# A change to a kernel

A Trainium2 kernel in Tile. Each change is traced through the code before it is run; then its result is given, and at the end why.

## The inputs

From the reference program:

~~~python
D_MODEL = 1024
BATCH = 1
SEQ = 512
DEPTH = 2
GRID_W = 64
CTX_LEN = 256
EPS = 1e-6
F_GROUPS = 4
F_GROUP_DIM = D_MODEL // 16
F_WIDTH = F_GROUPS * F_GROUP_DIM
M_HEADS = 4
M_HEAD_DIM = 3 * D_MODEL // 32
M_WIDTH = M_HEADS * M_HEAD_DIM
M_CHUNK = 64
K_CONV = 5
A_HEADS = 4
A_NOPE = 64
A_ROPE = 32
A_V = 3 * D_MODEL // 32
A_WIDTH = A_HEADS * A_V
Q_LORA = D_MODEL // 4
KV_LORA = D_MODEL // 8
Q_BLOCK = 128
ROPE_THETA = 10000.0
MLP_HIDDEN = 4 * D_MODEL
IN_WIDTHS = (F_WIDTH, M_WIDTH, M_WIDTH, M_WIDTH, M_WIDTH, 4 * M_HEADS, Q_LORA, KV_LORA, A_ROPE)
IN_WIDTH = F_WIDTH + 4 * M_WIDTH + 4 * M_HEADS + Q_LORA + KV_LORA + A_ROPE
MIX_WIDTH = F_WIDTH + M_WIDTH + A_WIDTH
HEAD_DIM = 64
A_Q_HEADS = 8
A_KV_HEADS = 2
B_GROUPS = ((128, 1), (512, 4), (2048, 16))
B_HEADS = 4
N_B = len(B_GROUPS)
D_FF = 4 * D_MODEL
A_Q_W = A_Q_HEADS * HEAD_DIM
A_KV_W = A_KV_HEADS * HEAD_DIM
B_W = B_HEADS * HEAD_DIM
IN_W = sum(IN_SIZES)
_drawn_inputs = setup_inputs
def setup_inputs(seed=0):
    out = dict(first_inputs(seed))
    for name, value in second_inputs(seed + 1).items():
        if name != "x":
            out[name + "_2"] = value
    return out
def setup_inputs(seed=0):
    import zlib
    import numpy as np
    out = dict(_drawn_inputs(seed))
    spreads = {}
    factors = {'g_norm1': 8.0,
     'g_norm2': 4.667,
     'g_mlstm': 8.0,
     'g_q_norm': 8.0,
     'g_kv_norm': 8.0,
     'g_final': 3.007,
     'g_mix_2': 4.308,
     'q_norm_a_2': 8.0,
     'k_norm_a_2': 8.0,
     'q_norm_b_2': 8.0,
     'k_norm_b_2': 8.0}
    for name, (base, spread) in spreads.items():
        noise = np.random.default_rng([zlib.crc32(name.encode()), seed]).standard_normal(out[name].shape)
        drawn = base * np.exp(spread * noise) if base else spread * noise
        out[name] = __import__('jax').numpy.asarray(drawn.astype(out[name].dtype))
    for name, factor in factors.items():
        out[name] = (out[name] * factor).astype(out[name].dtype)
    return out
~~~

## The kernel

This version passes the check below. Parts that the changes do not touch are left out, as marked.

~~~python
from contextlib import ExitStack
import numpy as np
import concourse.bacc as bacc
import concourse.bass as bass
import concourse.tile as tile
from concourse import mybir
from concourse.bass_utils import run_bass_kernel_spmd
F32 = mybir.dt.float32
F32R = mybir.dt.float32r
BF16 = mybir.dt.bfloat16
AF = mybir.ActivationFunctionType
ALU = mybir.AluOpType
# ... lines 13 to 19 left out
HALVES = (slice(0, 256), slice(256, 512))
TAPS = None
class Cols:
    def __init__(self):
        self.parts, self.at, self.n = [], {}, 0
    def add(self, name, a):
        a = np.asarray(a)
        assert a.shape[0] == 128 and a.ndim == 2, (name, a.shape)
        self.at[name] = (self.n, a.shape[1])
        self.parts.append(a)
        self.n += a.shape[1]
    def array(self):
        return np.ascontiguousarray(np.concatenate(self.parts, axis=1))
def feature_cols(v):
    return np.asarray(v).reshape(-1, 128).T
def units(w):
    k, m = w.shape
    return np.ascontiguousarray(w.reshape(k // 128, 128, m // 128, 128).transpose(2, 1, 0, 3))
# ... lines 38 to 43 stand in the diff
        credit += nb / na
        while credit >= 1:
            credit -= 1
            if next(b, None) is None:
                credit = -1e9
        yield True
    for _ in b:
        yield True
class Stream:
    def __init__(self, name, n, v, x, t):
        self.name, self.n, self.v, self.x, self.t = name, n, v, x, t
        self.sums, self.wsums, self.h, self.r = {}, {}, [], {}
class Kernel:
    def __init__(self, nc, tc, st, d, at):
        self.nc, self.tc, self.d, self.at = nc, tc, d, at
        pool = lambda name, bufs, **k: st.enter_context(tc.tile_pool(name=name, bufs=bufs, **k))
        self.const = pool("const", 1)
        self.xp = pool("xp", 1)
        self.wp = pool("wp", 2)
        self.main = pool("main", 1)
        self.bank, self.rotate = "pm", False
        self.bg, self.rounds_done, self.pace, self.credit = iter(()), 0, 0, 0
        self.ps = pool("ps", 2, space=bass.MemoryType.PSUM)
        self.dram = pool("dram", 1, space=bass.MemoryType.DRAM)
        self.n_split = self.n_project = 0
    def col(self, name, i=0, n=1, rows=slice(0, 128)):
        o, m = self.at[name]
        assert i + n <= m
        return self.cols[rows, o + i:o + i + n]
    def psum(self, tag, shape):
        return self.ps.tile(shape, F32, tag=tag, name=tag, bufs=2)
    def new(self, tag, shape, name, dt=F32):
        if tag in MAIN:
            return self.main.tile(list(shape), dt, tag=tag, name=name, bufs=MAIN[tag])
        return self.pool.tile(list(shape), dt, tag=tag, name=name, bufs=self.bufs[tag])
    def tap(self, name, ap):
        if TAPS is not None:
            t = self.nc.dram_tensor("tap_" + name, list(ap.shape), F32, kind="ExternalOutput").ap()
            self.nc.sync.dma_start(out=t, in_=ap.bitcast(F32) if ap.dtype == F32R else ap)
    def split(self, hi, lo, src, eng=None):
        nc = self.nc
        nc.scalar.copy(out=hi, in_=src)
        (eng or nc.vector).tensor_tensor(out=lo, in0=src, in1=hi.bitcast(F32), op=ALU.subtract)
    def weights(self, src, nk, nm=128, dve=False, extra=None):
        nc = self.nc
        raw = self.wp.tile([128, nk, nm], F32, tag="raw", name="raw", bufs=3)
        nc.sync.dma_start(out=raw, in_=src)
        if extra:
            hi, lo = (self.new(extra, [128, nk, nm], "w3", F32R) for _ in range(2))
        else:
            hi = self.wp.tile([128, nk, nm], F32R, tag="whi", name="whi", bufs=2)
            lo = self.wp.tile([128, nk, nm], F32R, tag="wlo", name="wlo", bufs=2)
        self.split(hi, lo, raw, nc.vector if dve else nc.gpsimd)
        return hi, lo
    def mm3(self, out, w, xs, ks=None, wide=False):
        nc = self.nc
        hi, lo = w
        n, wide = len(xs), wide or out.shape[-1] > 256
        for i, (xh, xl) in enumerate(xs):
            k = ks[i] if ks else i
            nc.tensor.matmul(out, hi[:, k], xh, start=i == 0, stop=False)
            nc.tensor.matmul(out, hi[:, k], xl, start=False, stop=False)
            if wide:
                nc.tensor.matmul(out, lo[:, k], xh, start=False, stop=i == n - 1)
        if not wide:
            for i, (xh, xl) in enumerate(xs):
                nc.tensor.matmul(out, lo[:, ks[i] if ks else i], xh, start=False, stop=i == n - 1)
# ... lines 111 to 132 left out
    def load_consts(self):
# ... lines 134 to 145 left out
        self.ones = c.tile([128, 128], F32, name="ones")
# ... lines 147 to 175 left out
    def gemv_now(self, r, src, out, tag, start, stop):
        nc = self.nc
        for k in range(8):
            if tag == "raw":
                t = self.wp.tile([128, 4, 256], F32, tag="raw", name="g4", bufs=3)
                nc.sync.dma_start(out=t, in_=src[r, k].rearrange("p (q c) -> p q c", q=4))
                g = [t[:, q] for q in range(4)]
            else:
                g = []
                for e in range(2):
                    t = self.wp.tile([128, 512], F32, tag=("g", "ga")[e], name="g", bufs=2)
                    nc.sync.dma_start(out=t, in_=src[r, k][:, 512 * e:512 * e + 512])
# ... lines 188 to 192 left out
    def gemvs_now(self, mod, rounds, src, bias):
        ps = self.psum("p2", [128, 4, 256])
        for i, r in enumerate(rounds):
            yield from self.gemv_now(r, src, ps[:, i], "gc", i % 2 == 0, i % 2 == 1)
            if i % 2:
                for j in (i - 1, i):
                    self.mod_cols(mod, ps[:, j], bias, 8 * rounds[j], 2, 2)
    def gemv_later(self, mod, r, src, bias, vs):
        nc = self.nc
        for hf in range(2):
            acc = [self.wp.tile([128, 512], F32, tag="ga", name="ga", bufs=2) for _ in vs]
            for k in range(8):
                g = self.wp.tile([128, 512], F32, tag="g", name="g", bufs=2)
                nc.sync.dma_start(out=g, in_=src[r, k][:, 512 * hf:512 * hf + 512])
                for a, v in zip(acc, vs):
                    sk = self.svec[:, 8 * v + k:8 * v + k + 1]
                    if k == 0:
                        nc.vector.tensor_scalar(out=a, in0=g, scalar1=sk, scalar2=None, op0=ALU.mult)
                    else:
                        nc.vector.scalar_tensor_tensor(out=a, in0=g, scalar=sk, in1=a, op0=ALU.mult, op1=ALU.add)
                yield True
            ps = self.psum("pt", [128, 128])
            for q in range(4):
                for j, a in enumerate(acc):
                    nc.tensor.matmul(ps[32 * q:32 * q + 32], self.hot[:, j], a[:, 128 * q:128 * q + 128],
                                     start=j == 0, stop=j == len(acc) - 1, tile_position=(0, 32 * q))
            self.mod_cols(mod, ps, bias, 8 * r + 4 * hf, 1, len(vs))
        self.rounds_done += 1
    def later(self, rounds):
        for a in rounds:
            yield from self.gemv_later(*a)
    def tick(self):
        self.credit += self.pace
        while self.credit >= 1:
            self.credit -= 1
            next(self.bg, None)
    def until(self, n):
        while self.rounds_done < n:
            next(self.bg)
    def gain(self, name, g, sc):
        a = self.const.tile([128, 8], F32, name=name)
# ... lines 234 to 263 stand in the diff
        r = s.r[weighted]
        self.rsqrt(r[:, H], ps, 1.0 / 1024, t, EPS * EPS if weighted else EPS)
# ... lines 266 to 273 stand in the diff
            t = self.new("h", [128, 2, 512], "h", F32R)
        elif "hc" in self.bufs:
            t = self.new("hc", [128, 2, 256], "h", F32R)
        else:
            if k % 2 == 0:
                s.two = self.new("h", [128, 2, 2, 256], "h", F32R)
            t = s.two[:, k % 2]
        return t[:, 0], t[:, 1]
    def norm_mod(self, s, a, sh, r=None, classes=False):
        r = self.norm_r(s) if r is None else r
        s.h = []
        for k in range(8):
            s.h.append(self.h_tile(s, k))
            self.mod_block(s, k, a, sh, r, slice(0, s.n), classes)
            yield True
    def mod_block(self, s, k, a, sh, r, H, classes=False):
# ... lines 290 to 309 stand in the diff
                    two = self.psum("p2", [128, 2, 512])
# ... lines 311 to 318 stand in the diff
            self.residual(s, m0 + i, ps, ga, H)
            norm(s, m0 + i, H=H)
            if m0 + i == 7 and H.start == 0:
                hook()
    def project(self, src, xs, n, nk=8):
        self.n_project += 1
        w = self.weights(src, nk, dve=self.dve_split(), extra="w3" if self.rotate and self.n_project % 3 == 0 else None)
        ps = self.psum(self.bank, [128, n])
        self.mm3(ps, w, xs)
        self.tick()
        return ps
    def dve_split(self):
        self.n_split += 1
        return self.split_every and self.n_split % self.split_every == 0
    def residual(self, s, m, ps, ga, H=slice(None), classes=False):
# ... lines 334 to 346 stand in the diff
                if head and c == 0 and i < SKEWED:
# ... lines 348 to 362 stand in the diff
                for m in range(8 - SKEWED if hook and last else 8):
                    w = self.weights(down[8 * c + m], 8, dve=self.dve_split())
                    for s, hs, ga in (turn,) if last else zip(ss, hid, gas):
                        ps = self.psum("pm", [128, s.n])
                        self.mm3(ps, w, hs)
                        self.residual(s, m, ps, ga, classes=classes and c == 0)
# ... lines 369 to 378 stand in the diff
        two = self.new("Wc", [128, 2, s.n], "hid", F32R)
        return two[:, 0], two[:, 1]
    def relu2(self, s, ps, out):
        nc, n = self.nc, ps.shape[-1]
        hi, lo = out
        r = self.new(s.t, [128, n], "relu")
# ... lines 385 to 390 stand in the diff
        nc, d = self.nc, self.d
        def get(name, dt=F32):
            t = pool.tile(list(d[name].shape), dt, name=name)
            nc.sync.dma_start(out=t, in_=d[name])
            return t
        self.identb = get("identb", BF16)
        self.tri = get("tri", BF16)
        self.rep = get("rep")
# ... lines 399 to 403 left out
        nc.vector.tensor_tensor(out=self.sel2, in0=self.ident[:, 0:64], in1=self.ident[:, 64:128], op=ALU.add)
    def rms_small(self, s, ps_list, gains, scale, split_tag):
        nc, n = self.nc, s.n
        raws, sqs = [], []
        for ps in ps_list:
            raw = self.new(s.t, [128, n], "raw_s")
            nc.scalar.copy(out=raw, in_=ps)
            sq = self.new(s.t, [128, n], "sq_s")
            nc.vector.tensor_tensor(out=sq, in0=raw, in1=raw, op=ALU.mult)
            raws.append(raw)
            sqs.append(sq)
        pm = self.psum("pt", [128, n])
        for i, sq in enumerate(sqs):
            nc.tensor.matmul(pm, self.ones, sq, start=i == 0, stop=i == len(sqs) - 1)
        t = self.new(s.t, [128, n], "r_s")
        self.rsqrt(t, pm, scale, self.new(s.t, [128, n], "v_s"))
        out = []
        for raw, g in zip(raws, gains):
            nc.vector.scalar_tensor_tensor(out=raw, in0=raw, scalar=g, in1=t, op0=ALU.mult, op1=ALU.mult)
            hi = self.new(split_tag, [128, n], "lat", F32R)
            lo = self.new(split_tag, [128, n], "lat", F32R)
            self.split(hi, lo, raw)
            out.append((hi, lo))
        return out
    def latents(self, s, l, full, ctx, o):
        nc, d, n, hs = self.nc, self.d, s.n, s.h
        src = d["w1_in"][l]
        keep = ctx is None
        nk = n if keep else n + 256
        R = slice(64, 96)
        ps = self.project(src[0], hs, n)
        G = self.new("r3", [16, nk], "G")
        nc.scalar.activation(out=G[:, 0:n], in_=ps[0:16], func=AF.Identity, bias=self.col(f"bg{l}", 0, 1, slice(0, 16)))
        kr = self.new(s.t, [128, n], "kr")
        if keep:
            nc.scalar.copy(out=kr[R], in_=ps[R])
        else:
            self.rope(kr[R], ps[R], self.rope1[R, 0, :], self.rope1[R, 1, :], SWAP8, n, R)
        if not keep:
# ... lines 443 to 449 stand in the diff
            nc.sync.dma_start(out=kt[64:96, 0:n], in_=kr[R])
            kA.append(kt)
        yield True
        if full:
            pq = [self.project(src[2], hs, n)]
            yield True
            pq.append(self.project(src[3], hs, n))
            gq = self.const.tile([128, 2], F32, name=f"gq{l}{s.name}")
            nc.vector.tensor_scalar(out=gq, in0=self.col(f"gq{l}", 0, 2), scalar1=96.0 ** -0.5, scalar2=None, op0=ALU.mult)
            o["q"] = self.rms_small(s, pq, [gq[:, i:i + 1] for i in range(2)], 1.0 / 256, "W")
            yield True
        o.update(G=G, kA=kA)
    def first_projections(self, s, l, full, ctx, o):
        nc, d, n = self.nc, self.d, s.n
        nb = n // 128
        keep = ctx is None
        kA, lat = o["kA"], o["kv"]
        wkv = self.weights(d["w1_ukv"][l], 1, 640)
        for i in range(2):
            ps = self.psum("pm", [128, n])
            self.mm3(ps, [w[:, :, 128 * i:128 * i + 128] for w in wkv], lat)
# ... lines 471 to 475 left out
        for b in range(nb):
            ps = self.psum("pm", [128, 384])
            B = slice(128 * b, 128 * b + 128)
# ... lines 479 to 483 left out
            VA.append(v)
        yield True
        o["VA"] = VA
        if keep:
            s.kept = {"G": self.dram.tile([16, n], F32, name=f"kG{l}"), "kA": self.dram.tile([4, 96, n], F32, name=f"kkA{l}"),
                      "VA": self.dram.tile([nb, 128, 384], F32, name=f"kVA{l}"), "VM": self.dram.tile([nb, 128, 384], F32, name=f"kVM{l}")}
            nc.sync.dma_start(out=s.kept["G"], in_=o["G"])
            for h in range(4):
                nc.sync.dma_start(out=s.kept["kA"][h], in_=kA[h])
            for b in range(nb):
                nc.sync.dma_start(out=s.kept["VA"][b], in_=VA[b])
# ... lines 495 to 520 left out
    def rope(self, out, ps, cos, sin, swap, n, rows):
        nc = self.nc
        sh = self.new("t", [128, n], "rope_s")
# ... lines 524 to 545 left out
        for H, ps in pieces:
# ... lines 547 to 552 left out
    def conv_projections(self, s, l, full, o):
        n = s.n
        o["qk"] = qk = self.dram.tile([768, n], F32, name=f"qk{l}{s.name}")
        for b in range(6) if full else range(3, 6):
            ps = self.project(self.d["w1_in"][l][4 + b], s.h, n)
            self.conv_silu(s, l, b, ps, qk[128 * b:128 * b + 128])
            yield True
    def value_projections(self, s, l, ctx, o):
        nc, n = self.nc, s.n
        VM = [self.new("V", [128, 384], "VM") for _ in range(n // 128)]
        for i in range(3):
            self.token_major(s, [(slice(0, n), self.project(self.d["w1_in"][l][10 + i], s.h, n))], [v[:, 128 * i:128 * i + 128] for v in VM])
            yield True
        if ctx is None:
            s.kept["kM"] = o["qk"]
            for b in range(n // 128):
                nc.sync.dma_start(out=s.kept["VM"][b], in_=VM[b])
        else:
            for b in range(2):
                v = self.new("V", [128, 384], "VM")
                nc.sync.dma_start(out=v, in_=ctx["VM"][b])
                VM.append(v)
        o["VM"] = VM
    def out_gates(self, s, l, o):
        nc, n, hs = self.nc, s.n, s.h
# ... lines 578 to 584 left out
    def put_y(self, s, ys, i, src, tokens=slice(None)):
# ... lines 586 to 592 left out
    def fourier(self, s, l, ys):
        nc, d, n, hs = self.nc, self.d, s.n, s.h
# ... lines 595 to 602 left out
        V = []
# ... lines 604 to 627 left out
    def mla(self, s, o, ya):
# ... lines 629 to 633 left out
        for half in range(n // 256):
# ... lines 635 to 657 left out
            acc = [self.psum("pt", [128, 2, 256]), self.psum("pt", [128, 1, 256])]
# ... lines 659 to 665 left out
            H = slice(256 * half, 256 * half + 256)
# ... lines 667 to 680 left out
    def gate_rows(self, s, l, G):
# ... lines 682 to 702 left out
        for dr in range(2):
            P = slice(32 * dr, 32 * dr + 32)
            im = ic = 0.0
            for a, e in segs:
# ... lines 707 to 709 left out
                last = e - 1 if dr == 0 else a
# ... lines 711 to 722 left out
        for dr in range(2):
            pm = self.psum("pt", [128, n])
# ... lines 725 to 729 left out
    def mlstm(self, s, l, o, ctx, rows_cc, ys):
# ... lines 731 to 747 left out
        acc, late = {}, iter(())
# ... lines 749 to 788 left out
        for Q in range(nq):
# ... lines 790 to 793 left out
            for p in order:
                dirs = [dr for dr in range(2) if p in sets[dr]]
                W = {}
# ... lines 797 to 804 left out
    def mlstm_out(self, s, l, o, Q, acc, negm, ys):
        nc = self.nc
        cQ = slice(256 * Q, 256 * Q + 256)
        H = {}
        for dr in range(2):
# ... lines 810 to 818 left out
            for j, w in ((0, 2), (2, 1)):
                nc.vector.tensor_tensor(out=H[dr][:, j:j + w], in0=a[:, j:j + w], in1=rec.to_broadcast([128, w, 256]), op=ALU.mult)
        yield True
        H0, sq = H[0], H[1]
        nc.gpsimd.tensor_tensor(out=H0, in0=H0, in1=sq, op=ALU.add)
        nc.scalar.activation(out=sq, in_=H0, func=AF.Square)
        pr = self.psum("pt", [128, 256])
        for j in range(3):
            nc.tensor.matmul(pr, self.bd32, sq[:, j], start=j == 0, stop=j == 2)
        r = self.new("ta", [128, 256], "hr")
        self.rsqrt(r, pr, 1.0 / 96, self.new("ta", [128, 256], "hv"))
        for j in range(3):
            nc.vector.scalar_tensor_tensor(out=sq[:, j], in0=H0[:, j], scalar=self.col(f"gm{l}", j), in1=r, op0=ALU.mult, op1=ALU.mult)
            nc.gpsimd.tensor_tensor(out=sq[:, j], in0=sq[:, j], in1=o["so"][j][:, cQ], op=ALU.mult)
            self.put_y(s, ys, 2 + j, sq[:, j], cQ)
        yield True
    def mixers1(self, s, l, ctx, tail=iter(()), o=None, out=None):
        o, ya, ys = {} if o is None else o, [], [None] * 8
        drain(self.latents(s, l, True, ctx, o))
        def projections():
            if "qk" not in o:
                yield from self.conv_projections(s, l, True, o)
            yield from self.value_projections(s, l, ctx, o)
            yield from self.out_gates(s, l, o)
            if s.name == "x":
                yield from self.fourier(s, l, ys)
        steps = (3 if "qk" in o else 9) + 3 + (5 if s.name == "x" else 0)
        fill = projections()
        for _ in range(SPACER):
            next(fill)
        rc = self.gate_rows(s, l, o["G"])
        drain(self.first_projections(s, l, True, ctx, o))
        rec = self.mlstm(s, l, o, ctx, rc, ys)
        if s.name == "x":
            drain(weave(fill, self.mla(s, o, ya), steps - SPACER, 10))
        else:
            drain(weave(fill, self.mla(s, o, ya), steps - SPACER, 5))
            for _ in self.bg:
                pass
        self.bank = "pm"
        def rest():
            if s.name == "c":
                yield from self.fourier(s, l, ys)
            for j in range(3):
# ... lines 863 to 887 stand in the diff
        ys = []
        for i in range(8):
            t = self.new("t", [128, s.n], "yc")
            self.nc.sync.dma_start(out=t, in_=s.y[i])
            two = self.new("W", [128, 2, s.n], "yc", F32R)
            self.split(two[:, 0], two[:, 1], t)
            ys.append((two[:, 0], two[:, 1]))
        return ys
    def load_consts2(self, pool):
        nc, d = self.nc, self.d
        def get(name, dt=F32):
            t = pool.tile(list(d[name].shape), dt, name=name)
# ... lines 900 to 904 left out
    def head_block(self, pieces, l, kind, tab):
        nc = self.nc
        raw = self.new("t", [128, 512], "hraw")
        sq = self.new("t", [128, 512], "hsq")
        for H, ps in pieces:
            nc.scalar.copy(out=raw[:, H], in_=ps)
            nc.scalar.activation(out=sq[:, H], in_=ps, func=AF.Square)
        pr = self.psum("pt", [128, 512])
        nc.tensor.matmul(pr, self.bd64, sq, start=True, stop=True)
# ... lines 914 to 916 left out
        nc.vector.stream_shuffle(sq, raw, SWAP16)
        nc.vector.scalar_tensor_tensor(out=sq, in0=sq, scalar=g[:, 1:2], in1=self.rope2[:, tab, 1], op0=ALU.mult, op1=ALU.mult)
        nc.vector.scalar_tensor_tensor(out=raw, in0=raw, scalar=g[:, 0:1], in1=self.rope2[:, tab, 0], op0=ALU.mult, op1=ALU.mult)
        nc.gpsimd.tensor_tensor(out=raw, in0=raw, in1=sq, op=ALU.add)
        out = self.new("qk", [128, 512], "qk2")
        nc.vector.tensor_tensor(out=out, in0=raw, in1=r, op=ALU.mult)
        return out
    def head_gains(self):
        nc = self.nc
        self.hg = self.const.tile([128, 32], F32, name="hg")
        nc.vector.tensor_copy(out=self.hg, in_=self.col("hgain", 0, 32))
        q = self.hg.rearrange("p (l t g) -> p l t g", l=2, g=4)[:, :, :, 0:2]
        nc.vector.tensor_scalar(out=q, in0=q, scalar1=0.125, scalar2=None, op0=ALU.mult)
    def gqa(self, q, k, V, outs):
        nc = self.nc
        for u in range(4):
            t = self.new("of", [128, 512], "oa")
            for half in range(2):
# ... lines 935 to 963 left out
                acc = self.psum("pt", [128, 256])
# ... lines 965 to 971 left out
    def dilated(self, u, q, k, V, outs):
        nc = self.nc
        t = self.new("of", [128, 512], "ob")
        for half in range(2):
# ... lines 976 to 1009 left out
            acc = self.psum("pt", [128, 256])
# ... lines 1011 to 1023 left out
    def mixers2(self, s, l, ga, hook, aside):
        nc, d, hs = self.nc, self.d, s.h
        src = d["w2_in"][l]
# ... lines 1027 to 1029 left out
        V = lambda i, b: vt[(4 * i + b) // 3][:, (4 * i + b) % 3]
        put = lambda i, ps: self.token_major(s, ps, [V(i, b) for b in range(4)])
        some = [[] for _ in range(SKEWED)]
        for e, H, ps in self.head(src, hs, "P"):
# ... lines 1034 to 1037 left out
        qb, kb, of = {}, {}, []
# ... lines 1039 to 1046 left out
        drain(weave(weave(dil_proj(0), aside, 9, 17), self.gqa(qa, ka, V, of), 26, 24))
        drain(weave(dil_proj(1), self.dilated(0, qb, kb, V, of), 9, 10))
# ... lines 1049 to 1059 left out
        drain(weave(self.dilated(1, qb, kb, V, of), gates_ahead(), 10, 4))
        os = []
        for i, t in enumerate(of):
            self.tap(f"o{l}{i}", t)
            hi = self.new("qk", [128, 512], "ohi", F32R)
            lo = self.new("qk", [128, 512], "olo", F32R)
# ... lines 1066 to 1068 left out
        for i in range(8):
            if i + 2 < 8:
                drain(gate(i + 2))
# ... lines 1072 to 1080 left out
            hi = self.new("W", [128, 512], "mix", F32R)
            lo = self.new("W", [128, 512], "mix", F32R)
# ... lines 1083 to 1090 left out
BUFS_C = {"tc": 8, "ta": 3, "dv": 2, "hk": 5, "hq": 5, "V": 6, "r3": 5, "cu": 2, "ya": 3, "cc": 1, "H": 2, "c1": 12, "w3": 2, "so": 3}
BUFS_X = {"ta": 3, "hk": 4, "hq": 4, "V": 10, "r3": 4, "cu": 1, "ya": 3, "cc": 1, "H": 2, "c1": 8}
BUFS_M = {"hc": 8, "Wc": 8, "tc": 8, "r3": 1, "hk": 4, "V": 4, "cu": 2, "ct": 8}
BUFS_MLP = {"w3": 2, "nt": 8}
BUFS_B = {"qk": 12, "of": 6, "V": 10, "P": 3, "c1": 12}
def context(K, pool, bufs):
    K.pool, K.bufs = pool, bufs
    ct = [K.new("ct" if "ct" in bufs else "W", [128, 256], f"ct{k}") for k in range(8)]
    for k in range(8):
        K.nc.sync.dma_start(out=ct[k], in_=K.d["ctx"][k])
    return Stream("c", 256, 1, ct, "tc")
def build(nc, tc, d, at, out):
    with ExitStack() as st:
        K = Kernel(nc, tc, st, d, at)
        K.split_every = 0
# ... lines 1106 to 1109 left out
        mod1 = [K.new_mod(f"mod1{l}", 2) for l in range(2)]
        mod2 = [K.new_mod(f"mod2{l}", 1) for l in range(2)]
        rounds = [(mod1[1], r, d["w1_mod"][1], "bmod1", (0, 1) if r < 2 else (0,)) for r in range(6)]
        rounds += [(mod2[l], r, d["w2_mod"][l], f"bada{l}", (2,)) for l in range(2) for r in range(6)]
        mod = lambda m, l, v, i: m[l][:, v, 8 * i:8 * i + 8]
        X = Stream("x", 512, 0, [K.xp.tile([128, 512], F32, name=f"x{k}") for k in range(8)], "t")
        ydram = K.dram.tile([8, 128, 256], F32, name="ydram")
        C = None
        with tc.tile_pool(name="const1", bufs=1) as c1:
            with tc.tile_pool(name="ctx", bufs=1) as pool:
                C = context(K, pool, BUFS_C)
                C.y = ydram
                for k in range(8):
                    K.norm_add(C, k)
                rc = K.norm_r(C)
                for r in range(2):
                    ps = K.psum("pt", [128, 256])
                    drain(K.gemv_now(r, d["w1_mod"][0], ps, "raw", True, True))
                    K.mod_cols(mod1[0], ps, "bmod0", 8 * r, 2, 2)
                def load_x():
                    for k in range(8):
                        nc.sync.dma_start(out=X.x[k], in_=d["x"][k])
                        K.norm_add(X, k)
                        yield True
                K.bg = weave(K.gemvs_now(mod1[0], range(2, 6), d["w1_mod"][0], "bmod0"), load_x(), 20, 8)
                K.split_every = 2
                drain(K.norm_mod(C, K.gain("a10c", K.col("g10", 0, 8), mod(mod1, 0, 1, 1)), mod(mod1, 0, 1, 0), rc))
# ... lines 1137 to 1139 left out
                def ahead():
                    yield from K.norm_mod(X, K.gain("a10x", K.col("g10", 0, 8), mod(mod1, 0, 0, 1)), mod(mod1, 0, 0, 0))
                    yield from K.conv_projections(X, 0, True, o)
                K.rotate = True
                K.mixers1(C, 0, None, ahead())
                K.rotate = False
                kept = C.kept
            K.bg = K.later(rounds)
            K.split_every = 0
            for l in range(2):
                with tc.tile_pool(name=f"x{l}", bufs=1) as pool:
                    K.pool, K.bufs = pool, BUFS_X
                    K.pace = PACE[1] if l == 0 else PACE[2]
# ... lines 1153 to 1168 stand in the diff
                        ss = [X, C]
                    gas = [mod(mod1, l, s.v, 5) for s in ss]
                    K.pace = PACE[3] if l == 0 else PACE[4]
                    if l == 0:
                        def next_c():
# ... lines 1174 to 1184 stand in the diff
                        gf = K.col("gfin", 0, 8)
                        nc.vector.tensor_tensor(out=wf, in0=gf, in1=gf, op=ALU.mult)
                        nc.vector.tensor_scalar(out=wf, in0=wf, scalar1=EPS, scalar2=None, op0=ALU.add)
                        weighted = lambda s, k, H=None: K.norm_add(s, k, wf, H)
                        def hook():
# ... lines 1190 to 1196 stand in the diff
                        def finish():
                            for k in range(8):
                                K.norm_add(X, k)
                                yield True
                            r = K.norm_r(X)
                            for k in range(8):
                                K.scaled(X.x[k], X.x[k], gf[:, k:k + 1], r, False)
                                yield True
        with tc.tile_pool(name="const2", bufs=1) as c2:
            K.load_consts2(c2)
            hook = lambda: K.norm_r(X, H=HALVES[0])
            for l in range(2):
              with ExitStack() as blk:
                with tc.tile_pool(name=f"b{l}", bufs=1) as pool:
                    K.pool, K.bufs = pool, BUFS_B
                    K.pace = PACE[5]
                    K.until(12 if l == 0 else 18)
                    K.mixers2(X, l, mod(mod2, l, 0, 2), hook, iter(()) if l else finish())
# ... lines 1215 to 1217 left out
                pool = K.pool = blk.enter_context(tc.tile_pool(name=f"mb{l}", bufs=1))
                K.bufs = BUFS_MLP
                a = K.gain(f"b2{l}", K.col(f"gmlp{l}", 0, 8), mod(mod2, l, 0, 4))
                K.norm_halves(X, a, mod(mod2, l, 0, 3))
                write = lambda s, k: nc.sync.dma_start(out=out[k], in_=s.x[k])
                K.mlp([X], d["w2_up"][l], d["w2_down"][l], [mod(mod2, l, 0, 5)], write if l else None, head=True, hook=None if l else hook)
                if l == 0:
                    K.until(18)
                    a = K.gain("b11", K.col("gmix1", 0, 8), mod(mod2, 1, 0, 1))
                    K.norm_halves(X, a, mod(mod2, 1, 0, 0))
                for k in range(8):
# ... lines 1229 to 1234 stand in the diff
SPACER = 3
def shape_constants():
    f = np.float32
    c = {}
    c["ident"] = np.eye(128, dtype=f)
    bf = mybir.dt.np(BF16)
    c["identb"] = np.eye(128).astype(bf)
    s, t = np.arange(128)[:, None], np.arange(128)[None]
# ... lines 1243 to 1274 left out
    for g in range(2):
        G = slice(64 * g, 64 * g + 64)
# ... lines 1277 to 1308 left out
def pack_inputs(i):
# ... lines 1310 to 1316 left out
    for l in range(DEPTH):
# ... lines 1318 to 1347 left out
        kv = i["w_ukv"][l].reshape(128, 1, 4, 160)
# ... lines 1349 to 1357 left out
        w2_in.append(units(np.concatenate(cols, axis=1)))
# ... lines 1359 to 1364 left out
    mod = lambda w: np.ascontiguousarray(w.reshape(2, 8, 128, 6, 1024).transpose(0, 3, 1, 2, 4))
# ... lines 1366 to 1369 left out
    for name, up, down in (("w1", "w_up", "w_down"), ("w2", "w_ff1_2", "w_ff2_2")):
# ... lines 1371 to 1374 left out
    arrays, at = pack_inputs({k: np.asarray(v) for k, v in inputs.items()})
# ... lines 1376 to 1384 left out
~~~

## The check

Each version is built for the chip and then run in the instruction-level simulator with its race detector on. The run must end, and the outputs must be finite and agree with the reference within bounds. A version can fail by a data race, a semaphore race, a deadlock, NaN or inf, wrong values, a read of memory that it has not written, or a refusal by the build. The simulator fills memory that was never written with NaN and refuses most reads of bytes that still belong to an earlier tile. Tile gives a tile its slot at its first write; tiles of one tag take their slots in the order in which the code first writes them, while other ready work may be reordered; a deadlock over slots is found when the kernel is built.

## Change 1, to the kernel above

~~~diff
--- before.py
+++ after.py
@@ -38,6 +38,10 @@
 def drain(g):
     for _ in g:
         pass
+def by_classes(t):
+    return t.rearrange("p (r u) -> p r u", r=4)
+def cut(t, H, classes):
+    return by_classes(t)[:, :, H.start // 4:H.stop // 4] if classes else t[:, H]
 def weave(a, b, na, nb):
     credit = 0.0
     for _ in a:
@@ -234,30 +238,36 @@
         self.nc.vector.scalar_tensor_tensor(out=a, in0=sc, scalar=1.0, in1=g, op0=ALU.add, op1=ALU.mult)
         return a
     def norm_tag(self, s, H):
-        return s.t if H.stop - H.start == s.n else "nt" if "nt" in self.bufs else "of"
+        if H.stop - H.start == s.n:
+            return s.t
+        return next((t for t in ("nt", "of", "ta") if t in self.bufs), s.t)
     def norm_add(self, s, k, w=None, H=None):
         nc = self.nc
         H = H or slice(0, s.n)
+        n = H.stop - H.start
         sums = s.sums if w is None else s.wsums
-        if H.start == 0:
-            if k == 0:
-                sums["all"] = self.new("m", [128, s.n], "acc")
-            sums[k] = self.new(self.norm_tag(s, H), [128, s.n], "sq")
-        acc, sq, x = sums["all"], sums[k], s.x[k][:, H]
+        if k == 0 and H.start == 0:
+            sums["all"] = self.new("m", [128, s.n], "acc")
+        sq = self.new(self.norm_tag(s, H), [128, n], "sq")
+        acc, x = sums["all"][:, H], s.x[k][:, H]
         if w is None:
-            nc.scalar.activation(out=sq[:, H], in_=x, func=AF.Square)
+            nc.scalar.activation(out=sq, in_=x, func=AF.Square)
         else:
-            nc.vector.scalar_tensor_tensor(out=sq[:, H], in0=x, scalar=w[:, k:k + 1], in1=x, op0=ALU.mult, op1=ALU.mult)
-        if 0 < k < 7:
-            nc.vector.tensor_tensor(out=acc[:, H], in0=sums[0][:, H] if k == 1 else acc[:, H], in1=sq[:, H], op=ALU.add)
+            nc.vector.scalar_tensor_tensor(out=sq, in0=x, scalar=w[:, k:k + 1], in1=x, op0=ALU.mult, op1=ALU.mult)
+        if k == 0 or k == 7:
+            sums[k, H.start] = sq
+        elif k == 1:
+            nc.vector.tensor_tensor(out=acc, in0=sums.pop((0, H.start)), in1=sq, op=ALU.add)
+        else:
+            nc.vector.tensor_tensor(out=acc, in0=acc, in1=sq, op=ALU.add)
     def norm_r(self, s, weighted=False, H=None):
         nc = self.nc
         H = H or slice(0, s.n)
         n = H.stop - H.start
         ps = self.psum("pt", [128, n])
         sums = s.wsums if weighted else s.sums
-        for i, p in enumerate((sums["all"], sums[7])):
-            nc.tensor.matmul(ps, self.ones, p[:, H], start=i == 0, stop=i == 1)
+        for i, p in enumerate((sums["all"][:, H], sums.pop((7, H.start)))):
+            nc.tensor.matmul(ps, self.ones, p, start=i == 0, stop=i == 1)
         t = self.new(self.norm_tag(s, H), [128, n], "v")
         if H.start == 0:
             s.r[weighted] = self.new("m", [128, s.n], "r")
@@ -266,8 +276,8 @@
         return r
     def scaled(self, out, x, a, r, classes):
         if classes:
-            out = out.rearrange("p (r u) -> p u r", r=4)
-            x, r = (t.rearrange("p (u r) -> p u r", r=4) for t in (x, r))
+            out = by_classes(out)
+            x, r = (t.rearrange("p (u r) -> p r u", r=4) for t in (x, r))
         self.nc.vector.scalar_tensor_tensor(out=out, in0=x, scalar=a, in1=r, op0=ALU.mult, op1=ALU.mult)
     def h_tile(self, s, k):
         if s.n == 512:
@@ -290,20 +300,21 @@
         nc = self.nc
         y = self.new(s.t, [128, H.stop - H.start], "y")
         self.scaled(y, s.x[k][:, H], a[:, k:k + 1], r[:, H], classes)
-        hi, lo = s.h[k]
-        nc.scalar.activation(out=hi[:, H], in_=y, func=AF.Identity, bias=sh[:, k:k + 1])
-        nc.vector.scalar_tensor_tensor(out=lo[:, H], in0=y, scalar=sh[:, k:k + 1], in1=hi[:, H].bitcast(F32), op0=ALU.add, op1=ALU.subtract)
-    def norm_halves(self, s, a, sh, weighted=False):
+        hi, lo = (cut(t, H, classes) for t in s.h[k])
+        if classes:
+            y = by_classes(y)
+        nc.scalar.activation(out=hi, in_=y, func=AF.Identity, bias=sh[:, k:k + 1])
+        nc.vector.scalar_tensor_tensor(out=lo, in0=y, scalar=sh[:, k:k + 1], in1=hi.bitcast(F32), op0=ALU.add, op1=ALU.subtract)
+    def norm_halves(self, s, a, sh, weighted=False, classes=False):
         s.h = [self.h_tile(s, k) for k in range(8)]
-        for k in range(8):
-            if k == SKEW:
-                self.norm_r(s, weighted, HALVES[1])
-            self.mod_block(s, k, a, sh, s.r[weighted], HALVES[0])
-        for k in range(8):
-            self.mod_block(s, k, a, sh, s.r[weighted], HALVES[1])
-    def skewed(self, ws, xs):
+        for H in HALVES:
+            for k in range(8):
+                if k == SKEW and H.start == 0:
+                    self.norm_r(s, weighted, HALVES[1])
+                self.mod_block(s, k, a, sh, s.r[weighted], H, classes)
+    def skewed(self, ws, xs, classes=False):
         for j, H in enumerate(HALVES):
-            part = [(h[:, H], l[:, H]) for h, l in xs]
+            part = [(cut(h, H, classes), cut(l, H, classes)) for h, l in xs]
             for i, w in enumerate(ws):
                 t = j * len(ws) + i
                 if t == 2:
@@ -311,8 +322,8 @@
                 ps = two[:, t % 2, 0:256] if t in (2, 3) else self.psum("pt" if t == 5 else "pm", [128, 256])
                 self.mm3(ps, w, part, wide=WIDE)
                 yield i, H, ps
-    def head(self, src, xs, extra):
-        return self.skewed([self.weights(src[i], 8, extra=None if i else extra) for i in range(SKEWED)], xs)
+    def head(self, src, xs, extra, classes=False):
+        return self.skewed([self.weights(src[i], 8, extra=None if i else extra) for i in range(SKEWED)], xs, classes)
     def tail(self, s, src, xs, ga, norm, hook, extra):
         m0 = 8 - SKEWED
         for i, H, ps in self.skewed([self.weights(src[m], 8, extra=extra if m == 7 else None) for m in range(m0, 8)], xs):
@@ -334,13 +345,14 @@
         nc, x = self.nc, s.x[m][:, H]
         if classes:
             t = self.new("t", [128, 512], "xc")
-            nc.vector.scalar_tensor_tensor(out=t.rearrange("p (r u) -> p r u", r=4), in0=ps.rearrange("p (r u) -> p r u", r=4),
+            nc.vector.scalar_tensor_tensor(out=by_classes(t), in0=by_classes(ps),
                                            scalar=ga[:, m:m + 1], in1=x.rearrange("p (u r) -> p r u", r=4), op0=ALU.mult, op1=ALU.add)
             nc.scalar.copy(out=x, in_=t)
         else:
             nc.vector.scalar_tensor_tensor(out=x, in0=ps, scalar=ga[:, m:m + 1], in1=x, op0=ALU.mult, op1=ALU.add)
-    def mlp(self, ss, up, down, gas, norm=None, between=None, head=False, hook=None, classes=False):
+    def mlp(self, ss, up, down, gas, norm=None, aside=None, head=False, hook=None, classes=False):
         norm = norm or self.norm_add
+        lead = 0 if len(ss) == 1 else LEAD
         for c in range(4):
             hid = [[] for _ in ss]
             for i in range(8):
@@ -348,15 +360,19 @@
                     if i == 0:
                         s, = ss
                         hid[0] += [self.hid_tile(s) for _ in range(SKEWED)]
-                        for e, H, ps in self.head(up, s.h, "w3"):
-                            self.relu2(s, ps, [t[:, H] for t in hid[0][e]])
+                        for e, H, ps in self.head(up, s.h, "w3", classes):
+                            self.relu2(s, ps, [cut(t, H, classes) for t in hid[0][e]])
+                    continue
+                if c == 0 and i < lead:
+                    if i == 0:
+                        ws = [self.weights(up[e], 8) for e in range(lead)]
+                        for s, hs in zip(ss, hid):
+                            for w in ws:
+                                self.up(s, w, hs)
                     continue
                 w = self.weights(up[8 * c + i], 8, dve=self.dve_split())
                 for s, hs in zip(ss, hid):
-                    ps = self.psum("pm", [128, s.n])
-                    self.mm3(ps, w, s.h)
-                    hs.append(self.hid_tile(s))
-                    self.relu2(s, ps, hs[-1])
+                    self.up(s, w, hs)
                 self.tick()
             last = c == 3
             for turn in reversed(list(zip(ss, hid, gas))) if last else (None,):
@@ -369,10 +385,15 @@
                         if last:
                             norm(s, m)
                     self.tick()
-                if between and turn and turn[0] is not ss[0]:
-                    between()
+                    if aside and last and s is ss[0]:
+                        next(aside)
         if hook:
             self.tail(s, down[24:32], hs, ga, norm, hook, "w3")
+    def up(self, s, w, hs):
+        ps = self.psum("pm", [128, s.n])
+        self.mm3(ps, w, s.h)
+        hs.append(self.hid_tile(s))
+        self.relu2(s, ps, hs[-1])
     def hid_tile(self, s):
         if s.n == 512:
             return [self.new("W", [128, s.n], "hid", F32R) for _ in range(2)]
@@ -385,6 +406,8 @@
         nc.scalar.activation(out=r, in_=ps, func=AF.Relu)
         q = self.new(s.t, [128, n], "relu2")
         nc.vector.tensor_tensor(out=q, in0=r, in1=r, op=ALU.mult)
+        if len(hi.shape) == 3:
+            r, q = by_classes(r), by_classes(q)
         nc.scalar.activation(out=hi, in_=r, func=AF.Square)
         nc.vector.tensor_tensor(out=lo, in0=q, in1=hi.bitcast(F32), op=ALU.subtract)
     def load_consts1(self, pool):
@@ -443,7 +466,7 @@
             nc.sync.dma_start(out=G[:, n:], in_=ctx["G"])
         yield True
         ps = self.project(src[1], hs, n)
-        o["kv"] = self.rms_small(s, [ps], [self.col(f"gkv{l}")], 1.0 / 128, "W")
+        o["kv"] = self.rms_small(s, [ps], [self.col(f"gkv{l}")], 1.0 / 128, "Wc" if "Wc" in self.bufs else "W")
         kA = []
         for h in range(4):
             kt = self.new("hk", [96, nk], "kA")
@@ -863,25 +886,30 @@
                 self.put_y(s, ys, 5 + j, ya[j])
                 yield True
             if out:
-                yield from out(ys)
+                o["out"] = out(ys)
+                for _ in range(8 - HELD):
+                    next(o["out"])
+                    yield True
             yield from tail
         drain(weave(rest(), rec, 11, 27 if s.name == "x" else 10))
         self.bank = "pm"
         return ys
     def keys1(self, s, l):
         o = {}
-        drain(self.latents(s, l, False, None, o))
-        drain(self.conv_projections(s, l, False, o))
-        drain(self.first_projections(s, l, False, None, o))
-        drain(self.value_projections(s, l, None, o))
-    def out1(self, s, l, ys, ga, k0, k1):
+        yield from self.latents(s, l, False, None, o)
+        yield from self.conv_projections(s, l, False, o)
+        yield from self.first_projections(s, l, False, None, o)
+        yield from self.value_projections(s, l, None, o)
+    def out1(self, s, l, ys, ga, k0, k1, H=None):
+        H = H or slice(0, s.n)
+        xs = [(ys[k][0][:, H], ys[k][1][:, H]) for k in (0, 1, 5, 6, 7, 2, 3, 4)[k0:k1]]
         for i in range(8):
             w = self.weights(self.d["w1_out"][l][i][:, k0:k1], k1 - k0, dve=self.dve_split())
-            ps = self.psum(self.bank, [128, s.n])
-            self.mm3(ps, w, [ys[k] for k in (0, 1, 5, 6, 7, 2, 3, 4)[k0:k1]])
-            self.residual(s, i, ps, ga)
+            ps = self.psum(self.bank, [128, H.stop - H.start])
+            self.mm3(ps, w, xs, wide=True)
+            self.residual(s, i, ps, ga, H)
             if k1 == 8:
-                self.norm_add(s, i)
+                self.norm_add(s, i, H=H)
             self.tick()
             yield True
     def read_y(self, s):
@@ -1153,16 +1181,24 @@
                     def out_fa(ys):
                         K.until(0 if l == 0 else 6)
                         yield from K.out1(X, l, ys, mod(mod1, l, 0, 2), 0, 5)
-                    ys = K.mixers1(X, l, kept, o=o if l == 0 else None, out=out_fa)
+                    o = o if l == 0 else {}
+                    ys = K.mixers1(X, l, kept, o=o, out=out_fa)
+                    drain(o["out"])
                     yc = K.read_y(C) if l == 0 else None
-                    drain(K.out1(X, l, ys, mod(mod1, l, 0, 2), 5, 8))
+                    K.split_every = 2
+                    for H in HALVES:
+                        drain(K.out1(X, l, ys, mod(mod1, l, 0, 2), 5, 8, H))
+                        if H.start == 0:
+                            K.norm_r(X, H=H)
+                    K.split_every = 0
                 a = K.gain(f"a2{l}x", K.col(f"g2{l}", 0, 8), mod(mod1, l, 0, 4))
-                drain(K.norm_mod(X, a, mod(mod1, l, 0, 3), classes=l == 1))
                 with tc.tile_pool(name=f"m{l}", bufs=1) as pool:
                     ss = [X]
-                    K.pool, K.bufs = pool, BUFS_MLP
+                    K.pool, K.bufs = pool, BUFS_MLP if l else BUFS_M
                     if l == 0:
                         C = context(K, pool, BUFS_M)
+                    K.norm_halves(X, a, mod(mod1, l, 0, 3), classes=l == 1)
+                    if l == 0:
                         drain(K.out1(C, 0, yc, mod(mod1, 0, 1, 2), 0, 8))
                         a = K.gain("a20c", K.col("g20", 0, 8), mod(mod1, 0, 1, 4))
                         drain(K.norm_mod(C, a, mod(mod1, 0, 1, 3)))
@@ -1174,11 +1210,13 @@
                             K.until(2)
                             a = K.gain("a11c", K.col("g11", 0, 8), mod(mod1, 1, 1, 1))
                             drain(K.norm_mod(C, a, mod(mod1, 1, 1, 0)))
-                        K.mlp(ss, d["w1_up"][l], d["w1_down"][l], gas, between=next_c)
+                            yield from K.keys1(C, 1)
+                        keys = next_c()
+                        K.mlp(ss, d["w1_up"][l], d["w1_down"][l], gas, aside=keys)
                         K.pace = 0
                         a = K.gain("a11x", K.col("g11", 0, 8), mod(mod1, 1, 0, 1))
                         drain(K.norm_mod(X, a, mod(mod1, 1, 0, 0)))
-                        K.keys1(C, 1)
+                        drain(keys)
                         kept = C.kept
                     else:
                         wf = K.const.tile([128, 8], F32, name="wf")
@@ -1190,7 +1228,7 @@
                             K.until(8)
                             K.pace = 0
                             K.norm_r(X, True, HALVES[0])
-                        K.mlp(ss, d["w1_up"][l], d["w1_down"][l], gas, weighted, hook=hook, classes=True)
+                        K.mlp(ss, d["w1_up"][l], d["w1_down"][l], gas, weighted, head=True, hook=hook, classes=True)
                         a = K.gain("b10", K.col("gmix0", 0, 8), mod(mod2, 0, 0, 1))
                         nc.vector.tensor_tensor(out=a, in0=a, in1=gf, op=ALU.mult)
                         K.norm_halves(X, a, mod(mod2, 0, 0, 0), True)
@@ -1229,6 +1267,8 @@
                     K.tap(f"z{l}{k}", X.x[k])
 SKEW = 3
 SKEWED = 3
+HELD = 2
+LEAD = 2
 WIDE = False
 PACE = (1.8, 0, 0, 1.6, 1.6, 0, 1.6)
 BANK = "pm"
~~~

### Trace

1. The hunks in order.
 - Helpers `by_classes` and `cut`: a 3-D view [128, 4, u].
 - `norm_tag`: falls through "nt", "of", "ta", then `s.t`.
 - `norm_add`/`norm_r`: "sq" tiles are as wide as `H`; those of k=0 and k=7 are keyed `(k, H.start)` and popped on use.
 - `scaled`, `mod_block`, `norm_halves`, `skewed`, `head`: accept `classes`.
 - `mlp`: `aside` replaces `between`; `LEAD` = 2 units come first; new `up`.
 - `relu2`: 3-D views.
 - `latents`: "Wc" for `kv` where it exists.
 - `mixers1`: holds back 2 of the 8 steps of `out`.
 - `keys1`: becomes a generator.
 - `out1`: takes `H` and uses `wide=True`.
 - `build`: x norm in halves across pools x{l} and m{l}, `BUFS_M` at l=0, keys woven into the MLP, `head=True` at l=1.

2. Keys of `sums`, plain path (H = 0:512 or 0:256). k=0 stores `(0,0)`, k=1 pops it and writes `acc`, k=2..6 add, and k=7 stores `(7,0)`. `norm_r` pops `(7,0)`. Callers are C at the start, `load_x` then `norm_mod`, `finish` and both streams in the l=0 MLP. Each has one `norm_r`, so no KeyError arises.

3. Keys in the mixed path (`tail`). k=0..4 come full-width from the `range(8 - SKEWED ...)` loop, and k=5,6,7 come per half. `(0,0)` is popped at full width by k=1. k=7 gives `(7,0)` and `(7,256)`; the hook pops the first, and `norm_halves` at k=3 the second. In the new `out1` path all k run per half: `(0,256)` is stored and popped in the second half, while `sums["all"]` is created only at H.start 0. Both halves of `acc` are written at k=1 before use. This closes.

4. Slots of "ta" (3 in `BUFS_X`). In `out1`, sq0 lives until k=1, later tiles live for one add, and k=7 until `norm_r`. At most two or three are needed, and each release depends only on earlier work. The half-width [128, 256] equals the other "ta" tiles printed. For "of" (6), the half tail makes 6 tiles plus one "v", again with short lives.

5. Does `(7,256)` outlive its pool? It is a "ta" tile of pool x{l}. The `with` of x{l} ends before `a = K.gain(f"a2{l}x"...`, yet `norm_halves` reads it inside m{l}. Tile makes a tile's release depend on all of its accessors, so an overlapping m{l} tile has to wait for the `norm_r` matmul. At l=0 `context` writes eight "ct" tiles by DMA first in program order; can that close a cycle? The matmul needs `acc`, the sq tile, `self.ones` and a "pt" bank; `acc` and the sq tile are fed by `out1`, whose weight DMAs precede the ct loads. The first three `mod_block`s use "t" and "h", which no `BUFS_M` entry lists and which stood outside these pools before. "v" falls to "t" at l=0, and at l=1 to "nt", written only after the matmul. No cycle follows. How a pool's closing treats a later traced read is not printed; the mixers2-to-mb{l} crossing of an "of" tile in the base has the same form, but without intervening pool writes. A small risk stays.

6. `norm_halves` order. `norm_r(X, H=H)` for H0 creates `s.r[False]` and fills columns 0:256. The first three blocks use H0 only. At k=3 columns 256:512 are filled, and the H1 blocks follow. No unwritten `r` is read.

7. Class layout. A full h tile holds token 4u+r at 128r+u. For H1 (tokens 256..511), x viewed `(u r) -> r u` has u=0..63, and `by_classes(y)` is [128, 4, 64]. `cut(h, H1)` selects u=64..127, that is tokens 4*64=256 onward. In H0 it selects 0..63. All 512 columns are covered once. The two `activation`/`scalar_tensor_tensor` operands have matching [128, 4, 64] shapes, and partitions come from dim 0.

8. `head` with classes. The rhs is [128, 4, 64] and the output [128, 256]: 256 columns each, with free order (r, u). `relu2` reshapes r and q with `by_classes` and writes `cut(t, H)`, so hid gets the same order as h. Later units read the full h contiguously. `residual` at c=0 pairs class-ordered ps with x `(u r)`, as before. Is a 3-D moving operand against a 2-D output accepted? No printed line rules on a builder check; the counts agree, and the array streams columns. "w3" is in `BUFS_MLP`, used at l=1.

9. `LEAD`. With ss=[X, C], two weight pairs are made at c=0, i=0; "whi" and "wlo" have 2 slots each and "raw" 3. X uses both, then C both; the third pair is requested only afterwards. `hid` gets entries 0 and 1 per stream, and i=1 only continues. The order of hidden units is kept.

10. Aside count. In the last turn C goes first, then X; `s is ss[0]` gives 8 `next` calls. The yields of `keys1` visible are 2 (latents, not full), 3 (blocks 3..5), at least 1, and 3: nine or more. No StopIteration occurs, and `drain(keys)` finishes the rest before `kept = C.kept`.

11. Data for the aside. All of C's `norm(s, m)` are done before X's turn, so `norm_mod(C)` reads complete sums. Tag "m": X's k=0 only calls tile(); its `acc` is first written at k=1, after the aside has written C's `r`. Write order stays C acc, C r, X acc, as with `between`. "hc" slots free because C's last `up` precedes.

12. "Wc". `kv` needs two [128, 256] tiles in slots of [128, 2, 256]; C's last hid tiles were read in C's turn, which precedes. "r3", "hk", "V", "cu" and "tc" are in `BUFS_M`, which is current. `K.until(2)` runs `bg` from the aside, never from inside `bg`, so no generator reenters itself.

13. Held `out`. `out1` builds xs at its first `next`, with ys 0,1,5,6,7 already set; 2..4 are not selected. Six steps run inside `rest`, and `drain(o["out"])` runs two more before `read_y`. `o` is set to {} at l=1, so no stale "qk" exists. ys 0,1,5,6,7 live longer; `put_y`'s tag is in omitted lines, but ys 2..4 of the first Q already overlapped them in the base.

14. `out1` with `wide=True`: `start` only at the first matmul, `stop` at the last `lo` product, in a tile of its own bank. `xs` slices are [128, 256], `residual` gets the same `H`. Legal and complete.

15. Weighing. No certain fault was found. The riskiest new access is the read of `(7,256)` from closed pool x{l}, covered by releases that depend on all accessors, and with no back edge into m{l}. The 3-D rhs of `head` is the other uncertainty. The forecast is a pass, with a remaining chance of a build refusal or a slot deadlock.

Verdict before the run: it passes the check (chance of passing: 72 in 100).

### Result

The version passed the check.

## Why change 1 passed

A near version deadlocked:

~~~text
DeadlockException: Deadlock detected!
Tile lat_10053 (needed by I-10055, InstTensorCopy from kernel.py::89) is waiting for a slot of tag 'W' of pool 'main' (bufs=16); all of that tag's slots are held by hid_8893, hid_8894, hid_8970, hid_8971, hid_9047, hid_9048, hid_9121, hid_9122, hid_9198, hid_9199, hid_9283, hid_9284, hid_9360, hid_9361, hid_9437, hid_9438.
Tile whi_10481 (needed by I-10483, InstTensorCopy from kernel.py::89) is waiting for a slot of tag 'whi' (without tag= or offset=, a tile's tag is its name) of pool 'wp' (bufs=2); all of that tag's slots are held by whi_10402, whi_10432.
[cut]
~~~

From that version to this one:

~~~diff
--- before.py
+++ after.py
@@ -467,5 +467,5 @@
         yield True
         ps = self.project(src[1], hs, n)
-        o["kv"] = self.rms_small(s, [ps], [self.col(f"gkv{l}")], 1.0 / 128, "W")
+        o["kv"] = self.rms_small(s, [ps], [self.col(f"gkv{l}")], 1.0 / 128, "Wc" if "Wc" in self.bufs else "W")
         kA = []
         for h in range(4):
~~~

The easiest place to break is the K/V latent split inside the woven keys. In the l=0 MLP's last chunk C's turn comes first, then X's. During X's turn `next(aside)` advances `keys1`, and its second call reaches `o["kv"] = self.rms_small(`. X's hid then fills tag "W": 8 hidden units with hi and lo, 16 tiles, all still read by the remaining `self.mm3(ps, w, hs)`. `"Wc" if "Wc" in self.bufs else "W"` sends the two latent tiles to "Wc" of `BUFS_M` (8 slots), whose C hid readers all lie in C's earlier turn.

The near version passed "W". Its message shows that: `lat_10053` waits while sixteen `hid` tiles hold all 16 slots. Those hid tiles are released only after X's last down matmul, whose weights are written later in the code. The message's second line has `whi_10481` waiting behind `whi_10402` and `whi_10432`; likely at least one of those two serves work that depends on the latents, but the cut text does not name their readers.

The rule is a slot rule, from the language's tag sharing and the message: a tile woven ahead of the last readers of all the holders of a full tag must not need a slot of that tag when each of those readers depends on the tile or waits behind work that does, for instance for a slot of another tag.

On a chip. No chip run of this version is shown, and a pass in the simulator leaves that open.

The trace in hindsight. Step 12 decided it: two latent tiles fit "Wc" slots and C's readers precede. It never set down that X's 16 hid tiles fill "W" at that moment, so it did not see what the line prevents, and step 15 ranked another access as riskiest.

Step 2 is false in "Callers are C at the start, `load_x` then `norm_mod`, `finish` and both streams": `out1(C, 0, yc, ..., 0, 8)` also calls `norm_add` at full width, with its own `norm_mod`, so its conclusion stands. Step 14 is false in "`xs` slices are [128, 256]" for one caller: `out_fa` passes no `H`, so its slices and its `ps` are 512 columns wide, which is still one bank.

The result settles the doubts of steps 5 and 8: the read of `(7,256)` after its pool closed, and the 3-D moving operand. Step 13's overlap in the base rests on left-out lines; step 11 rests on the unprinted "m" count.

To carry over. When a generator is woven into a loop that still reads a full set of tiles, list every tag the woven code writes and check that none has all its slots held until after the weave.
